# A change to a kernel

A Trainium2 kernel in raw Bass. Each change is traced through the code before it is run; then its result is given, and at the end why.

## The inputs

From the reference program:

~~~python
D_MODEL = 1024
BATCH = 1
SEQ = 256
DEPTH = 1
GRID_W = 64
CTX_LEN = 256
CONV_WIDTH = D_MODEL // 2
RET_HEADS = 4
RET_HEAD_DIM = (D_MODEL - CONV_WIDTH) // RET_HEADS
RET_WIDTH = RET_HEADS * RET_HEAD_DIM
MIX_WIDTH = CONV_WIDTH + RET_WIDTH
RET_CHUNK = 128
ROPE_BASE = 10000.0
N_EXPERTS = 16
EC_CAPACITY_FACTOR = 2
D_EXPERT = 2 * D_MODEL
RMS_EPS = 1e-6
GN_EPS = 1e-6
SPLITS = (CONV_WIDTH, CONV_WIDTH, CONV_WIDTH, RET_WIDTH, RET_WIDTH, RET_WIDTH, RET_WIDTH)
IN_COLS = sum(SPLITS)
SPLIT_IDX = tuple(int(s) for s in np.cumsum(SPLITS)[:-1])
CHUNK = 64
SSM_INNER = 1024
SSM_HEAD_DIM = 64
SSM_HEADS = SSM_INNER // SSM_HEAD_DIM
SSM_GROUPS = 2
SSM_STATE = 128
SSM_CONV = 4
SSM_CONV_DIM = SSM_INNER + 2 * SSM_GROUPS * SSM_STATE
LRU_WIDTH = 1024
LRU_BLOCKS = 16
LRU_BLOCK = LRU_WIDTH // LRU_BLOCKS
LRU_CONV = 4
LRU_C = 8.0
FFN_DIM = 3072
FFN_CONV = 3
N_BRANCHES = 2
N_IN = SSM_INNER + SSM_CONV_DIM + SSM_HEADS + 2 * LRU_WIDTH + N_BRANCHES * D_MODEL
def setup_inputs(seed=0):
    out = dict(first_inputs(seed))
    for name, value in second_inputs(seed + 1).items():
        if name != "x":
            out[name + "_2"] = value
    for name, value in third_inputs(seed + 2).items():
        if name != "x":
            out[name + "_3"] = value
    return out
def setup_inputs(seed=0):
    import zlib
    import numpy as np
    out = dict(_drawn_inputs(seed))
    spreads = {}
    factors = {'ssm_conv_b_2': 2.713,
     'lru_br_2': 8.0,
     'lru_bi_2': 8.0,
     'gate_b_2': 8.0,
     'ffn_conv_b_2': 3.191,
     'norm_gain_3': 5.452,
     'final_gain_3': 2.838,
     'rel_bias_3': 4.76,
     'gla_b_up_3': 5.438,
     'gla_norm_gain_3': 8.0,
     'swa_sinks_3': 8.0}
    for name, (base, spread) in spreads.items():
        noise = np.random.default_rng([zlib.crc32(name.encode()), seed]).standard_normal(out[name].shape)
        drawn = base * np.exp(spread * noise) if base else spread * noise
        out[name] = __import__('jax').numpy.asarray(drawn.astype(out[name].dtype))
    for name, factor in factors.items():
        out[name] = (out[name] * factor).astype(out[name].dtype)
    return out
~~~

## The kernel

This version passes the check below. Parts that the changes do not touch are left out, as marked.

~~~python
import math
from contextlib import ExitStack
from collections import namedtuple
import numpy as np
import concourse.bass as bass
from concourse import mybir
from concourse.alu_op_type import AluOpType as ALU
F32 = mybir.dt.float32
F32R = mybir.dt.float32r
U32 = mybir.dt.uint32
ACT = mybir.ActivationFunctionType
AXX = mybir.AxisListType.X
P = 128
# ... lines 14 to 16 left out
TT = SEQ // P
EPS = 1e-6
HEADS1 = 4
# ... lines 20 to 25 left out
REL_BUCKETS, REL_EXACT, REL_DIST = 32, 16, 128
AH = 8
TOEP = 383
TPITCH = 384
RING = 4
BLK = 4096
UNITS = 4
ADA_BLOCKS = 12
D1_UNITS = 28 + 8
D1_BLOCKS = D1_UNITS // UNITS
EXP_BLOCKS = 12
IN2, OUT2 = 53, 8
EVEN3, ODD3 = 23, 20
# ... lines 39 to 48 stand in the diff
          ("conv_w", 12), ("conv_b", 4), ("decay", 8), ("ret_norm_g", 4), ("b_router", 16), ("w_router", 128),
          ("mix_pre", 8), ("mix_post", 8), ("ssm_conv_w", 48), ("ssm_conv_b", 12), ("dt_bias", 1), ("a_log", 1),
          ("ssm_d", 8), ("ssm_norm", 8), ("lru_conv_w", 32), ("lru_conv_b", 8), ("lru_br", 8), ("lru_bi", 8),
          ("lru_lam", 8), ("gate_b", 16), ("ffn_pre", 8), ("ffn_post", 8), ("ffn_conv_w", 144), ("ffn_conv_b", 48),
          ("norm_gain", 16), ("final_gain", 8), ("gla_b_up", 2), ("gla_gain", 1), ("sinks", 8), ("rel", 8),
          ("gla_w_up", 256)]
SHARED = [("ident", 128), ("tok", 2), ("tok_rev", 2), ("half", 2)]
EARLY = [("swap", 128), ("cos_c", 256), ("sin_c", 256), ("cos_t", 128), ("sin_t", 128), ("row_rev", 256), ("row", 256)]
LATE = [("ssd_reset", 256), ("chunk_rows", 256), ("head_rows", 16), ("causal", 384), ("gla_reset", 256), ("gla_mask", 128)]
START = [("buckets", 2 * TOEP), ("ahead", 512), ("behind", 512)]
# ... lines 59 to 68 left out
START_AT, START_COLS = offsets(START)
# ... lines 70 to 74 left out
SEMS = """dense_sb ring_used dense_mm xc_ready lru_in ri_sig ri_mm cs_ready ssd_tr xbc_silu cb_mm ssd_sb cb_ready xs_tr
lmask_ready seg_ready bc_mm xdt_ready m_ready ya_pair ssd_y ya_sq ya_sum w_high x_ready dt_in dt_soft xbc_conv
lam_ready th_ready ly_gelu lru_neg lru_root seg_exp z_silu g_sig ya_gated ya_inv ya_rstd conv_step ffn_gelu
# ... lines 78 to 96 stand in the diff
def tile_count(name, k):
    return IN_AT[name][0] + k + 1
def ada_block(b):
    return FIRST.index(("ada", b))
def d1_block(unit):
    return FIRST.index(("dense", unit // UNITS))
# ... lines 103 to 106 left out
def conv_taps(dve, nc, link, out, src, w, bias, taps):
    link(nc.vector.tensor_scalar(out, src, w[:, taps - 1:taps], bias, ALU.mult, ALU.add))
    for s in range(1, taps):
        last = nc.vector.scalar_tensor_tensor(out=out[:, s:SEQ], in0=src[:, 0:SEQ - s], scalar=w[:, taps - 1 - s:taps - s],
                                              in1=out[:, s:SEQ], op0=ALU.mult, op1=ALU.add)
# ... lines 112 to 114 left out
def spread(ap, axis, n):
    a = ap.unsqueeze(axis)
    shape = list(a.shape)
    shape[axis] = n
    return a.broadcast_to(shape)
def program(nc, d, out):
    ctx = ExitStack()
    with ctx:
# ... lines 123 to 132 left out
        B = [ctx.enter_context(nc.psum_tensor(f"bank{i}", [P, 512], F32)) for i in range(8)]
# ... lines 134 to 146 left out
        def par(name, a=None, b=None):
            at, n = P_AT[name]
            return params[:, at + (0 if a is None else a):at + (n if b is None else b)]
        def con(name):
            at, n = C_AT[name]
            return consts[:, at:at + n]
        def tiles(a, n):
            return U[:, a * SEQ:(a + n) * SEQ]
# ... lines 155 to 158 left out
        def start_con(name):
            at, n = START_AT[name]
            return STARTERS[:, at:at + n]
# ... lines 162 to 177 left out
        MOD = small(256, 96).rearrange("p (n s) -> p n s", s=2)
        A1 = small(352, 16).rearrange("p (s k) -> p s k", s=2)
        A2 = small(368, 8)
        G1P = small(376, 8)
        G2P = small(384, 8)
        LG = small(392, 8)
        LT = small(400, 8)
        WFB = small(408, 16).rearrange("p (t h) -> p t h", t=TT)
# ... lines 186 to 204 left out
        STARTERS = tiles(16, 7)[:, 0:START_COLS]
        KQ = tiles3(16, 8)
        VX = tiles(24, 4).rearrange("p (t c) -> p t c", t=TT)
        KC = tiles(28, 4).rearrange("p (t h c) -> p t h c", t=TT, h=HEADS1)
# ... lines 209 to 211 left out
        DM_ = tiles(60, 8).rearrange("p (h m n) -> p h m n", h=HEADS1, m=TT)
        QFB = tiles3(68, 8)
        ROT = tiles(76, 4)
# ... lines 215 to 221 stand in the diff
        HT, HT_HIGH = (tiles(i, 8).rearrange("p (t c) -> p t c", t=TT) for i in (0, 60))
        XS = tiles(8, 17).rearrange("p (k j) -> p k j", k=KT)
        SEL = tiles(25, 4).rearrange("p (t j) -> p t j", t=TT)
# ... lines 225 to 262 left out
        def tensor_dense2(pe, dense_unit, unit, act, pu, base=None, first=True, last=True):
# ... lines 264 to 275 left out
        def tensor_block2(pe, mm, dense_unit, column_sum, column_sums):
# ... lines 277 to 311 left out
            def spread_decay(h):
# ... lines 313 to 317 left out
                mm(bank[:, SEQ:SSD_LEN], con("chunk_rows")[:, P:2 * P], lm[:, P:SEQ]).then_inc(s.bc_mm, 1)
# ... lines 319 to 362 left out
        def scalar_loop2(act, fn, units_done, first, rounds, between=None):
            mids = units_done[0]
            with act.Fori(0, rounds) as r:
                n = 0
                for j in range(ROUND):
# ... lines 368 to 374 left out
                    fn(U[:, bass.ds(at, SEQ)], B[(PU2 + unit) % 4][:, 0:SEQ], ACT.Copy).then_inc(s.dense_sb, 1)
                    blk, sub = d2_block(unit + AHEAD2), unit % UNITS
                    act.wait_ge(ring_loaded[blk % RING], r * 16 + uses(blk))
                    fn(w_high[:, (D1_UNITS + unit) % HIGHS, :], unit_weights(blk, sub), ACT.Copy).then_inc(s.w_high, 1)
# ... lines 379 to 381 left out
        def scalar_block2(act, fn, link, square, squares_of_x, root, unit_done, units_done, weight_high, split_high, splits_passed):
            def copy2(unit, dst, tile=None):
# ... lines 384 to 386 left out
                fn(dst, B[(PU2 + unit) % 4][:, 0:SEQ], ACT.Copy).then_inc(s.dense_sb, 1)
# ... lines 388 to 405 left out
            for k in range(KT):
# ... lines 407 to 411 left out
                fn(tiles(I_OF[k], 1), bank[:, SEQ:2 * SEQ], ACT.Sigmoid, bias=par("lru_bi", k, k + 1)).then_inc(s.ri_sig, 1)
# ... lines 413 to 422 left out
            def decay(h):
                act.wait_ge(s.seg_ready, h + 1)
                fn(SEG[h % 3], SEG[h % 3], ACT.Exp).then_inc(s.seg_exp, 1)
# ... lines 426 to 436 left out
            def gates(first):
                for k in (first, first + 1):
                    fn(GATE[:, k, :], GATE[:, k, :], ACT.Sigmoid, bias=par("gate_b", k, k + 1)).then_inc(s.g_sig, 1)
# ... lines 440 to 469 left out
            def activate(r, j):
# ... lines 471 to 474 left out
                if 7 <= j < 15:
                    act.wait_ge(s.act_full, r * 8 + tile_count("ffn", j - 7))
                    fn(rounded["work"][:, bass.ds(r * (ROUND * SEQ) + 2 * (j - 7) * SEQ, SEQ)],
                       U[:, bass.ds(r * (8 * SEQ) + (41 + j) * SEQ, SEQ)], ACT.Copy).then_inc(s.act_high, 1)
# ... lines 479 to 667 left out
                            v.tensor_tensor(rounded["work"][:, bass.ds(low, SEQ)], U[:, bass.ds(low, SEQ)],
                                            rounded["work"][:, bass.ds(high, SEQ)], ALU.subtract).then_inc(s.act_low, 1)
# ... lines 670 to 701 left out
        def bias_block(kind):
            toep = d["toep"]
# ... lines 704 to 837 left out
        def scalar_block3(act, fn, link, squares_of_x, root, unit_done, weight_high, split_high):
# ... lines 839 to 885 left out
            for h in range(4):
                act.wait_ge(s.o_mm, h + 1)
                fn(tiles(43 + h, 1), B[4 + h][:, 0:SEQ], ACT.Square).then_inc(s.o_sq, 1)
                fn(GO[:, h, :], B[4 + h][:, 0:SEQ], ACT.Copy).then_inc(s.o_sb, 1)
# ... lines 890 to 933 left out
        def vector_block3(dve, v, link, norm_invert, norm_to, final_norm, split_low):
# ... lines 935 to 956 left out
            v.tensor_tensor(by_chunk(KP), spread(cum[:, :, CHUNK - 1], 2, CHUNK), cum, ALU.subtract).then_inc(s.gl_left, 1)
# ... lines 958 to 980 left out
            def shift_scores(kind, scale):
                dve.wait_ge(s.bias_in, 32 * (kind + 1))
                for h in range(AH):
                    dve.wait_ge(s.lg_mm, AH * kind + h + 1)
                    v.scalar_tensor_tensor(out=LOG[:, h, :], in0=B[4 + h % 4][:, 0:3 * P], scalar=scale, in1=BIAS[:, h, :],
                                           op0=ALU.mult, op1=ALU.add).then_inc(s.lg_sb, 1)
                dve.wait_ge(s.lg_sb, AH * (kind + 1))
# ... lines 988 to 997 left out
            def normalise(kind):
                dve.wait_ge(s.lg_exp, kind + 1)
# ... lines 1000 to 1061 left out
        def _(sp):
# ... lines 1063 to 1067 left out
            ada = d["w_ada"].rearrange("(k p) n -> p k n", p=P)
# ... lines 1069 to 1115 left out
        def _(pe):
            def mm(o, lhsT, rhs, start=True, stop=True):
                return nc.tensor.matmul(o, lhsT, rhs, start=start, stop=stop)
# ... lines 1119 to 1151 left out
            def column_sum(i, k, bank=7):
                pe.wait_ge(s.norm_squared, KT * i + k + 1)
                if i and k == 0:
                    pe.wait_ge(s.norm_root, i)
                last = mm(B[bank][:, 0:SEQ], ones[:], SQ[:, k, :], k == 0, k == KT - 1)
                if k == KT - 1:
                    last.then_inc(s.norm_summed, 1)
# ... lines 1159 to 1167 stand in the diff
                arrived(slot)
                for kk in range(2):
                    k = 2 * b + kk
                    for j in range(4):
                        at = kk * DEXP + j * 512
                        last = mm(B[ADA_BANK[r]][32 * j:32 * j + 32, :], C2[:, k, :], ring[:, slot % RING, at:at + 512],
                                  k == 0, k == KT - 1)
                last.then_inc(s.ring_used, 1)
            def ada_transpose(r):
                pe.wait_ge(s.ada_sb, r + 1)
                for q in range(4):
# ... lines 1179 to 1192 stand in the diff
                for a in range(2):
                    for h in range(HEADS1):
                        for t in range(TT):
                            last = mm(B[6 + a][:, h * P:(h + 1) * P], KW[:, a, t, h * P:(h + 1) * P],
                                      VC[:, t, h * P:(h + 1) * P], t == 0, t == TT - 1)
                    last.then_inc(s.state_mm, 1)
            def scores(h):
                for m in range(TT):
                    last = mm(B[SCORE_BANK[h]][:, m * SEQ:(m + 1) * SEQ], KQR[:, h, m * P:(m + 1) * P], KQR[:, 4 + h, :])
                last.then_inc(s.score_mm, 1)
            def retention(h):
                pe.wait_ge(s.sd_ready, h + 1)
# ... lines 1205 to 1207 left out
                mm(bank, SFB[:, 0, h, :], QFB[:, h, :], False, False)
                mm(bank, SFB[:, 1, h, :], QFB[:, 4 + h, :], False, True).then_inc(s.y_mm, 1)
            pe.wait_ge(s.mod_ready, 1)
            for pu, (unit, act, t) in enumerate(DENSE1):
# ... lines 1212 to 1216 left out
                base = IN_AT[act][0] if pu in (0, TT) else None
                if t is None:
                    last = dense_unit(blk, sub, B[pu % 4], high, low, unit + 1, base)
# ... lines 1220 to 1225 stand in the diff
                            pe.wait_ge(s.toep_sb, 2)
# ... lines 1227 to 1234 stand in the diff
                        if i >= 2:
                            pe.wait_ge(s.qk_rot, i - 1)
                        mm(B[6 + i % 2][:], con("swap"), tiles(16 + 2 * i, 2)).then_inc(s.rot_mm, 1)
                if pu == STATES_AFTER:
                    context_states()
                if pu == STATES_AFTER + 1:
                    pe.wait_ge(s.state_sb, 2)
                    scores(0)
                    scores(1)
                if pu == STATES_AFTER + 2:
                    pe.wait_ge(s.qfb_ready, 1)
                    retention(0)
                    retention(1)
                if pu == STATES_AFTER + 3:
                    pe.wait_ge(s.y_sb, 2)
# ... lines 1250 to 1254 left out
                if pu == STATES_AFTER + 5:
                    pe.wait_ge(s.y_sb, 4)
                    for i in range(2):
                        mm(B[6 + i][:], ones[:], tiles(16 + 2 * i, 2)).then_inc(s.mean_mm, 1)
                if pu == STATES_AFTER + 6:
                    pe.wait_ge(s.ysq_ready, 1)
                    for i in range(2):
                        mm(B[6 + i][:], ones[:], tiles(16 + 2 * i, 2)).then_inc(s.var_mm, 1)
            for i in range(8):
                pu, unit = JOBS1 + i, 28 + i
                pe.wait_ge(s.dense_sb, pu - 3)
                blk, sub = d1_block(unit), unit % UNITS
                last = dense_unit(blk, sub, B[pu % 4], by_tile(as_r(MIX_HIGH)), by_tile(as_r(MIX)), unit + 1,
                                  base=None if i else IN_AT["mix"][0])
# ... lines 1269 to 1274 stand in the diff
            for k in range(KT):
                pe.wait_ge(s.h2_ready, k + 1)
                for t in range(TT):
                    last = mm(B[4 + t][:, 0:EXPERTS], H[:, k, t * P:(t + 1) * P], wr[:, k, :], k == 0, k == KT - 1)
            last.then_inc(s.router_mm, 1)
            pe.wait_ge(s.dense_sb, JOBS1 + 8)
            for n in range(4):
# ... lines 1282 to 1284 left out
                last.then_inc(s.ht_tr, 1)
            pe.wait_ge(s.aff_ready, 1)
            for t in range(TT):
                last = nc.tensor.transpose(B[7][0:EXPERTS, t * P:(t + 1) * P], LOGIT[:, t, :], ident)
            last.then_inc(s.aff_tr, 1)
# ... lines 1290 to 1293 left out
            pe.wait_ge(s.topk_ready, 1)
            mm(B[6][:], as_r(ONES_R[0:EXPERTS, :]), as_r(R16[0:EXPERTS, :])).then_inc(s.slot_mm, 1)
            mm(B[7][:, 0:EXPERTS], IDX4[0:EXPERTS, :], ident[0:EXPERTS, 0:EXPERTS])
            mm(B[7][:, EXPERTS:2 * EXPERTS], VAL4[0:EXPERTS, :], ident[0:EXPERTS, 0:EXPERTS]).then_inc(s.slot_mm, 1)
            pe.wait_ge(s.sel_ready, 1)
            pe.wait_ge(s.ht_low, 4)
            for k in range(KT):
                if k >= 4:
                    pe.wait_ge(s.xs_sb, k - 3)
# ... lines 1303 to 1306 left out
                last.then_inc(s.xs_mm, 1)
            pe.wait_ge(s.slots_ready, 1)
            clear(2)
            clear(3)
            pe.wait_ge(s.xs_sb, KT)
            with pe.Fori(0, EXPERTS) as e:
# ... lines 1313 to 1316 left out
                pe.wait_ge(s.xse_ready, e + 1)
# ... lines 1318 to 1327 left out
                pe.wait_ge(s.hid_ready, e + 1)
                for q in range(4):
                    last = nc.tensor.transpose(B[0][:, q * P:(q + 1) * P], HID[:, q * P:(q + 1) * P], ident)
                last.then_inc(s.hid_tr, 1)
                pe.wait_ge(s.hidt_sb, e + 1)
# ... lines 1333 to 1340 left out
                pe.wait_ge(s.selt_ready, e + 1)
                pe.wait_ge(s.y_low, e + 1)
                pe.wait_ge(s.y_high, e + 1)
# ... lines 1344 to 1346 left out
                last.then_inc(s.acc_done, 1)
            for q in range(4):
                last = mm(B[4 + q][:], ZERO[0:1, 0:P], ZERO[0:1, :], False, True)
            last.then_inc(s.acc_done, 1)
# ... lines 1351 to 1354 left out
        def _(act):
            steps = [0]
            def link(ins):
                steps[0] += 1
                ins.then_inc(s.act_step, 1)
                act.wait_ge(s.act_step, steps[0])
# ... lines 1361 to 1367 left out
            def fn(o, i, f, **kw):
                return nc.scalar.activation(o, i, f, **kw)
# ... lines 1370 to 1378 left out
            def split_high(high, full, shift=None):
# ... lines 1380 to 1382 left out
                if shift is None:
                    fn(high, full, ACT.Copy).then_inc(s.act_high, 1)
                else:
                    fn(high, full, ACT.Identity, bias=shift).then_inc(s.act_high, 1)
            def splits_passed(n):
                splits[0] += n
            def weight_high(n):
# ... lines 1390 to 1393 left out
                fn(w_high[:, n % HIGHS, :], unit_weights(blk, sub), ACT.Copy).then_inc(s.w_high, 1)
            def root(i, bank=7):
                fn(ROOT_WARM[:, i:i + 1], ones[:, 0:1], ACT.Sqrt)
                act.wait_ge(s.norm_summed, i + 1)
                fn(RS[:, i % 2, :], B[bank][:, 0:SEQ], ACT.Sqrt, scale=1.0 / DM, bias=EPS_COL).then_inc(s.norm_root, 1)
            act.dma_start(params[:], d["params"]).then_inc(s.params_in, 16)
# ... lines 1400 to 1406 stand in the diff
            link(fn(LT, par("decay"), ACT.Abs))
            link(fn(LT, LT, ACT.Exp, scale=-1.0))
            fn(LT, LT, ACT.Ln, bias=1.0).then_inc(s.decay_soft, 1)
            link(fn(LAMT, par("lru_lam"), ACT.Abs))
            link(fn(LAMT, LAMT, ACT.Exp, scale=-1.0))
            fn(LAMT, LAMT, ACT.Ln, bias=1.0).then_inc(s.lam_soft, 1)
            fn(NEGA, par("a_log"), ACT.Exp).then_inc(s.a_exp, 1)
            act.wait_ge(s.ctx_in, 16)
            for k in range(KT):
                square(k, CTXR[:, k, :])
            act.wait_ge(s.ones_ready, 2)
            root(0)
            act.wait_ge(s.x_in, 16)
# ... lines 1420 to 1425 stand in the diff
            ada_copy(0)
            for unit in range(UNITS):
                weight_high(unit)
            for k in range(KT):
# ... lines 1430 to 1451 stand in the diff
                unit_done(d1_block(unit), job_ends(unit, a, t))
                src, i = B[pu % 4][:, 0:SEQ], unit % 4
# ... lines 1454 to 1458 left out
                fn(dst, src, ACT.Copy, scale=float(P) ** -0.5 if unit < 4 else 1.0).then_inc(s.dense_sb, 1)
                if a == "x" and unit < 4:
                    weight_high(unit + UNITS)
                if a == "x" and unit == 4 and t == TT - 1:
                    for n in range(AHEAD1):
# ... lines 1464 to 1471 stand in the diff
                if pu == STATES_AFTER:
                    for a in range(2):
                        act.wait_ge(s.state_mm, a + 1)
                        fn(SFB[:, a].rearrange("p h c -> p (h c)"), B[6 + a][:], ACT.Copy).then_inc(s.state_sb, 1)
                if pu in (STATES_AFTER + 2, STATES_AFTER + 4):
                    for h in (0, 1) if pu == STATES_AFTER + 2 else (2, 3):
                        act.wait_ge(s.y_mm, h + 1)
                        fn(Y[:, h, :], B[SCORE_BANK[h]][:, 0:SEQ], ACT.Copy).then_inc(s.y_sb, 1)
                if pu == STATES_AFTER + 5:
                    act.wait_ge(s.yc_ready, 1)
                    fn(tiles(16, 4), tiles(20, 4), ACT.Square).then_inc(s.ysq_ready, 1)
                if pu == STATES_AFTER + 8:
                    act.wait_ge(s.yvar_ready, 1)
                    fn(tiles(52, 4), tiles(52, 4), ACT.Sqrt).then_inc(s.yrstd_ready, 1)
                if pu >= JOBS1 - 2:
                    split_high(MIX_HIGH[:, pu - (JOBS1 - 2), :], MIX[:, pu - (JOBS1 - 2), :])
            for k in range(2, KT):
                split_high(MIX_HIGH[:, k, :], MIX[:, k, :])
            for i in range(8):
                unit_done(d1_block(28 + i), block_ends(28 + i))
                square(i, B[(JOBS1 + i) % 4][:, 0:SEQ])
                fn(MO[:, i, :], B[(JOBS1 + i) % 4][:, 0:SEQ], ACT.Copy).then_inc(s.dense_sb, 1)
# ... lines 1494 to 1498 left out
            for k in range(KT):
                act.wait_ge(s.h2_scaled, k + 1)
                fn(H[:, k, :], H[:, k, :], ACT.Identity, bias=MOD[:, 24 + k, 0:1]).then_inc(s.h2_ready, 1)
            fn(as_r(ONES_R), ones[:], ACT.Copy)
            act.wait_ge(s.logit_shift, 1)
            fn(LOGIT, LOGIT, ACT.Exp).then_inc(s.aff_exp, 1)
            for n in range(4):
                act.wait_ge(s.ht_tr, n + 1)
                spot = slice((n % 2) * 512, (n % 2 + 1) * 512)
                fn(as_r(HT_HIGH[:, n // 2, spot]), B[n][:], ACT.Copy)
                fn(HT[:, n // 2, spot], B[n][:], ACT.Copy).then_inc(s.ht_sb, 1)
            for k in range(KT):
                act.wait_ge(s.xs_mm, k + 1)
                fn(XS[:, k, 0:EXPERTS * CAP], B[k % 4][:], ACT.Copy).then_inc(s.xs_sb, 1)
            with act.Fori(0, EXPERTS) as e:
                act.wait_ge(s.ring_used, e * EXP_BLOCKS + (EXP_BLOCK0 + 4))
                fn(SG, B[0][:], ACT.Silu).then_inc(s.silu_sb, 1)
                act.wait_ge(s.hid_tr, e + 1)
                fn(HIDT, B[0][:], ACT.Copy).then_inc(s.hidt_sb, 1)
                act.wait_ge(s.ring_used, e * EXP_BLOCKS + (EXP_BLOCK0 + 12))
                fn(YE[:, 0:512], B[2][:], ACT.Copy).then_inc(s.y_low, 1)
            act.wait_ge(s.acc_done, EXPERTS + 1)
# ... lines 1521 to 1525 left out
            last.then_inc(s.ffn_sb, 1)
# ... lines 1527 to 1532 left out
        def _(dve):
            steps = [0]
            v = nc.vector
            def link(ins):
                steps[0] += 1
                ins.then_inc(s.dve_step, 1)
                dve.wait_ge(s.dve_step, steps[0])
            def mark(ins):
                steps[0] += 1
                ins.then_inc(s.dve_step, 1)
# ... lines 1543 to 1551 left out
            def norm_invert(i):
                dve.wait_ge(s.norm_root, i + 1)
                v.reciprocal(RS[:, i % 2, :], RS[:, i % 2, :]).then_inc(s.norm_inverted, 1)
                dve.wait_ge(s.norm_inverted, i + 1)
# ... lines 1556 to 1578 left out
            def add_normed(i, src, gain):
                scaled = mark(times_rstd(i, src, src, gain, 0))
                for k in range(KT):
# ... lines 1582 to 1584 left out
                    dve.wait_ge(s.dve_step, done)
                    v.tensor_tensor(X[:, k, :], X[:, k, :], src[:, k, :], ALU.add).then_inc(s.x_ready, 1)
            v.memset(ones[:], 1.0).then_inc(s.ones_ready, 1)
            v.memset(EPS_COL, EPS).then_inc(s.ones_ready, 1)
            v.memset(small(0, KT * 32), 0.0).then_inc(s.zeros_ready, 1)
            dve.wait_ge(s.params_in, 16)
            dve.wait_ge(s.decay_soft, 1)
            v.scalar_tensor_tensor(out=LG, in0=par("decay"), scalar=0.0, in1=LT, op0=ALU.min,
                                   op1=ALU.subtract).then_inc(s.decay_ready, 1)
            def modulation(r):
                dve.wait_ge(s.ada_tr, r + 1)
                bias = par("b_ada", 16 * r, 16 * r + 16).rearrange("p (j q) -> p j q", j=4)
                v.tensor_tensor(MOD[:, 16 * r:16 * r + 16, :].rearrange("p (j q) s -> p j q s", j=4),
                                B[ADA_BANK[r] + 1][:].rearrange("p (q j m) -> p j q m", q=4, j=4)[:, :, :, 0:2],
                                spread(bias, 3, 2), ALU.add).then_inc(s.mod_ready, 1)
                dve.wait_ge(s.mod_ready, r + 1)
            def plus_one_times(o, scale, gain):
                link(v.scalar_tensor_tensor(out=o, in0=scale, scalar=1.0, in1=gain, op0=ALU.add, op1=ALU.mult))
            norm_invert(0)
            norm_invert(1)
            modulation(0)
            for a in range(2):
                plus_one_times(A1[:, a, :], MOD[:, 8:16, a], par("pre_mix_g"))
            norm_shifted(0, HC, CTXR, A1[:, 1, :], MOD[:, 0:8, 1], CTXR)
            norm_shifted(1, H, X, A1[:, 0, :], MOD[:, 0:8, 0], HH)
            dve.wait_ge(s.decay_ready, 1)
            dve.wait_ge(s.start_in, 16)
            for h in range(HEADS1):
                ramp = DM_[:, h].rearrange("p m n -> p (m n)")
                link(v.tensor_scalar(ramp, start_con("ahead"), LG[:, h:h + 1], None, ALU.mult))
                last = v.scalar_tensor_tensor(out=ramp, in0=start_con("behind"), scalar=LG[:, 4 + h:5 + h], in1=ramp,
                                              op0=ALU.mult, op1=ALU.add)
            last.then_inc(s.ramp_ready, 1)
            dve.wait_ge(s.consts_in, 16)
            dve.wait_ge(s.dense_sb, 2)
            rot = ROT.rearrange("p (t h c) -> p t h c", t=TT, h=HEADS1)
            half = P // 2
            cos = spread(con("cos_t").rearrange("p (t c) -> p t c", t=TT), 2, HEADS1)
            sin = spread(con("sin_t").rearrange("p (t c) -> p t c", t=TT), 2, HEADS1)
            ta = tiles(54, 2).rearrange("p (t h c) -> p t h c", t=TT, h=HEADS1)
            tb = tiles(56, 2).rearrange("p (t h c) -> p t h c", t=TT, h=HEADS1)
            k1, k2 = KC[:, :, :, 0:half], KC[:, :, :, half:P]
            v.tensor_tensor(rot[:, :, :, 0:half], k1, cos, ALU.mult)
            link(v.tensor_tensor(ta, k2, sin, ALU.mult))
            v.tensor_tensor(rot[:, :, :, 0:half], rot[:, :, :, 0:half], ta, ALU.subtract)
# ... lines 1630 to 1636 stand in the diff
            modulation(1)
            link(v.tensor_tensor(G1P, MOD[:, 16:24, 0], par("post_mix_g"), ALU.mult))
            dve.wait_ge(s.dense_sb, 14)
            link(v.tensor_tensor(KQR, KQ, spread(con("cos_c"), 1, 8), ALU.mult))
            for i in range(4):
                dve.wait_ge(s.rot_mm, i + 1)
                t2 = tiles3(2 * i, 2)
                link(v.tensor_tensor(t2, B[6 + i % 2][:].rearrange("p (k t) -> p k t", k=2), spread(con("sin_c"), 1, 2), ALU.mult))
                v.tensor_tensor(KQR[:, 2 * i:2 * i + 2, :], KQR[:, 2 * i:2 * i + 2, :], t2, ALU.add).then_inc(s.qk_rot, 1)
            dve.wait_ge(s.qk_rot, 4)
            v.tensor_tensor(QFB[:, 0:4, :], QFB[:, 0:4, :], KQR[:, 4:8, :], ALU.mult)
            v.tensor_tensor(QFB[:, 4:8, :], QFB[:, 4:8, :], KQR[:, 4:8, :], ALU.mult).then_inc(s.qfb_ready, 1)
            dve.wait_ge(s.dmat_ready, 1)
            for h in range(HEADS1):
# ... lines 1651 to 1659 stand in the diff
                link(v.tensor_tensor(C_[:, i, :], C_[:, i, :], XI_[:, i, :], ALU.mult))
                w = par("conv_w", 3 * i, 3 * i + 3)
                o, u = grid(XI_[:, i, :]), grid(C_[:, i, :])
                link(v.tensor_scalar(XI_[:, i, :], C_[:, i, :], w[:, 1:2], par("conv_b", i, i + 1), ALU.mult, ALU.add))
# ... lines 1664 to 1667 left out
            def convolution_gate(i):
                dve.wait_ge(s.dense_sb, JOBS1 - 3 + i)
                v.tensor_tensor(MIX[:, i, :], XI_[:, i, :], B_[:, i, :], ALU.mult).then_inc(s.act_full, 1)
            convolution(0)
            dve.wait_ge(s.y_sb, 4)
            for i in range(2):
                dve.wait_ge(s.mean_mm, i + 1)
                last = v.scalar_tensor_tensor(out=tiles(20 + 2 * i, 2), in0=B[6 + i][:], scalar=-1.0 / P, in1=tiles(16 + 2 * i, 2),
                                              op0=ALU.mult, op1=ALU.add)
            last.then_inc(s.yc_ready, 1)
            convolution(1)
            for i in range(2):
                dve.wait_ge(s.var_mm, i + 1)
                link(v.tensor_scalar(tiles(52 + 2 * i, 2), B[6 + i][:], 1.0 / P, EPS, ALU.mult, ALU.add))
            v.reciprocal(tiles(52, 4), tiles(52, 4)).then_inc(s.yvar_ready, 1)
            convolution(2)
            convolution(3)
            dve.wait_ge(s.yrstd_ready, 1)
# ... lines 1686 to 1690 left out
            dve.wait_ge(s.g_silu, 1)
            for h in range(HEADS1):
                v.scalar_tensor_tensor(out=MIX[:, 4 + h, :], in0=YC[:, h, :], scalar=par("ret_norm_g", h, h + 1),
# ... lines 1694 to 1699 stand in the diff
            norm_invert(3)
            for k in range(KT):
                times_rstd(3, H, X, A2, k).then_inc(s.h2_scaled, 1)
            v.memset(ZERO[0:1, :], 0.0)
            v.memset(XS[:, :, EXPERTS * CAP:], 0.0)
            dve.wait_ge(s.router_mm, 1)
            v.tensor_tensor(LOGIT[:, 0, :], B[4][:, 0:EXPERTS], par("b_router"), ALU.add)
            link(v.tensor_tensor(LOGIT[:, 1, :], B[5][:, 0:EXPERTS], par("b_router"), ALU.add))
            link(v.tensor_reduce(RMAX, LOGIT, AXX, ALU.max))
            v.tensor_tensor(LOGIT, LOGIT, spread(RMAX, 2, EXPERTS), ALU.subtract).then_inc(s.logit_shift, 1)
            dve.wait_ge(s.aff_exp, 1)
            link(v.tensor_reduce(RSUM, LOGIT, AXX, ALU.add))
            link(v.reciprocal(RSUM, RSUM))
            v.tensor_tensor(LOGIT, LOGIT, spread(RSUM, 2, EXPERTS), ALU.mult).then_inc(s.aff_ready, 1)
            dve.wait_ge(s.aff_tr, 1)
# ... lines 1715 to 1723 left out
            v.tensor_tensor(as_r(R16[0:e16, :].rearrange("p (e c) -> p e c", e=e16)), spread(IDXF[0:e16, :], 1, e16),
                            spread(ident[0:e16, 0:e16], 2, CAP), ALU.mult)
            v.tensor_copy(IDX4[0:e16, :].rearrange("p (j c) -> p j c", j=4), spread(IDXF[0:e16, :], 1, 4))
            v.tensor_copy(VAL4[0:e16, :].rearrange("p (j c) -> p j c", j=4), spread(VAL[0:e16, :], 1, 4)).then_inc(s.topk_ready, 1)
            dve.wait_ge(s.slot_mm, 1)
            for t in range(TT):
                last = v.tensor_scalar(as_r(SEL[:, t, :]), B[6][:], con("tok")[:, t:t + 1], None, ALU.is_equal)
            last.then_inc(s.sel_ready, 1)
            dve.wait_ge(s.slot_mm, 2)
            v.tensor_copy(small(460, 32), B[7][:, 0:32]).then_inc(s.slots_ready, 1)
            dve.wait_ge(s.xs_sb, KT)
            dve.wait_ge(s.slots_ready, 1)
            v.tensor_copy(XSE, XS[:, :, 0:CAP]).then_inc(s.xse_ready, 1)
            with dve.Fori(0, EXPERTS) as e:
                dve.wait_ge(s.ring_used, e * EXP_BLOCKS + (EXP_BLOCK0 + 8))
                dve.wait_ge(s.silu_sb, e + 1)
                v.tensor_tensor(HID, SG, B[1][:], ALU.mult).then_inc(s.hid_ready, 1)
                v.tensor_copy(XSE, XS[:, :, bass.ds(e * CAP + CAP, CAP)]).then_inc(s.xse_ready, 1)
                v.tensor_scalar(SELT, con("row"), SLOT_TOK[:, bass.ds(e, 1)], SLOT_GATE[:, bass.ds(e, 1)],
                                ALU.is_equal, ALU.mult).then_inc(s.selt_ready, 1)
                dve.wait_ge(s.ring_used, e * EXP_BLOCKS + (EXP_BLOCK0 + 12))
                v.tensor_copy(YE[:, 512:1024], B[3][:]).then_inc(s.y_high, 1)
            dve.wait_ge(s.ffn_sb, 1)
# ... lines 1747 to 1750 left out
def bucket_table():
# ... lines 1752 to 1757 left out
    for kind, limit in enumerate((P, SEQ)):
        row = np.where((dist >= 0) & (dist < limit), bucket, REL_BUCKETS)
        out[row, kind, np.arange(TOEP)] = 1.0
    return out.reshape(P, 2 * TOEP)
def const_table():
# ... lines 1763 to 1782 left out
    rel = n[None, None, :] - pos[:, :, None]
# ... lines 1784 to 1799 left out
def kernel(**inputs):
# ... lines 1801 to 1882 left out
    d["toep"] = nc.dram_tensor("bias_diagonals", (2 * AH, P, TPITCH), F32).ap()
# ... lines 1884 to 1887 left out
~~~

## The check

Each version is built for the chip and then run in the instruction-level simulator with its race detector on. The run must end, and the outputs must be finite and agree with the reference within bounds. A version can fail by a data race, a semaphore race, a deadlock, NaN or inf, wrong values, a read of memory that it has not written, or a refusal by the build. The simulator fills memory that was never written with NaN and refuses most reads of bytes that still belong to an earlier tile. The race detector takes semaphore waits and drains, with what follows from them, as order. Queue order serves between TensorE's matmuls and transposes, except in the row-tile case below; on another engine it does not order a compute instruction's write after an earlier compute instruction's read, whatever the distance. It also counts as data races, when nothing orders them, two engines on one PSUM bank and 32-partition quadrant, reads included; two matmuls from different row tiles of one tiling mode into one bank and quadrant; and two Pool instructions in which different Q7 cores both read or both write the same 16 partitions, the cores being counted from each operand's start partition. A wait on an engine's compute instruction covers its earlier compute instructions. Most reads of SBUF or PSUM bytes last written under another tensor's name are refused, padding included.

## Change 1, to the kernel above

~~~diff
--- before.py
+++ after.py
@@ -39,10 +39,9 @@
 D2_LAYERS = (IN2, 8, 8, 8, 2 * FT, 8 * 3, EVEN3, 8, ODD3, 8)
 D2_UNITS = sum(D2_LAYERS)
 D2_BLOCKS = D2_UNITS // UNITS
-FIRST = ([("ada", b) for b in range(4)]
-         + [("dense", 0), ("dense", 1), ("ada", 4), ("ada", 5), ("ada", 6), ("dense", 2), ("ada", 7), ("ada", 8)]
-         + [("dense", 3), ("ada", 9), ("ada", 10), ("dense", 4), ("ada", 11)]
-         + [("dense", b) for b in range(5, D1_BLOCKS)])
+FIRST = ([("ada", b) for b in range(4)] + [("dense", 0), ("ada", 4), ("ada", 5)]
+         + [(kind, b + (5 if kind == "ada" else 0)) for b in range(1, 7) for kind in ("dense", "ada")]
+         + [("dense", b) for b in range(7, D1_BLOCKS)])
 EXP_BLOCK0 = len(FIRST)
 D2_BLOCK0 = EXP_BLOCK0 + EXPERTS * EXP_BLOCKS
 PARAMS = [("cc", 16), ("b_ada", 48), ("pre_mix_g", 8), ("post_mix_g", 8), ("pre_ffn_g", 8), ("post_ffn_g", 8),
@@ -78,19 +77,19 @@
 act_full act_high a_exp late_in lam_soft act_low bias_in lg_sb lg_mm lg_ready pt_sb pt_tr ao_mm gl_mm kp_ready
 kp_tr att_mm bv_tr kpt_ready att_ready bv_sb bqh_ready kv_mm st_ready o_mm o_sq o_sb o_sum o_mean lg_shift lg_exp
 gl_in gl_soft gl_b gl_exp gl_left eg_silu oa_var o_rstd out_ready out_stored w_low ht_sb ht_low norm_squared
-norm_root norm_summed ones_ready ada_sb ada_tr c_ready consts_in start_in toep_mm kw_ready qk_rot state_mm
-score_mm sd_ready y_mm mod_ready toep_sb rot_mm state_sb qfb_ready y_sb mean_mm ysq_ready var_mm h2_ready
-router_mm ht_tr aff_ready aff_tr topk_ready slot_mm sel_ready xs_sb xs_mm slots_ready xse_ready hid_ready hid_tr
-hidt_sb selt_ready y_low y_high acc_done act_step params_in ctx_in x_in zeros_ready decay_soft toep_stored
-ramp_ready dmat_ready xi_ready g_silu yc_ready yvar_ready yrstd_ready h2_scaled logit_shift aff_exp silu_sb
-ffn_sb dve_step norm_inverted decay_ready""".split()
+norm_root norm_summed ada_sb ada_tr c_ready ones_ready consts_in kw_ready qk_rot state_mm score_mm sd_ready y_mm
+mod_ready start_in toep_mm toep_sb rot_mm state_sb qfb_ready y_sb mean_mm ysq_ready var_mm h2_ready router_mm
+ht_tr aff_ready aff_tr topk_ready slot_mm sel_ready xs_sb xs_mm slots_ready xse_ready hid_ready hid_tr hidt_sb
+selt_ready y_low y_high acc_done act_step params_in ctx_in x_in zeros_ready decay_soft toep_stored ramp_ready
+dmat_ready xi_ready g_silu yc_ready yvar_ready yrstd_ready h2_scaled logit_shift aff_exp silu_sb ffn_sb dve_step
+norm_inverted decay_ready""".split()
 DENSE1 = ([(0, "ctx", t) for t in range(TT)] + [(u, "x", None) for u in range(4)]
           + [(4, a, t) for a in ("ctx", "x") for t in range(TT)] + [(u, "x", None) for u in range(8, 28)])
 JOBS1 = len(DENSE1)
 SCORE_BANK = (6, 7, 6, 7)
 ADA_BANK = (0, 4, 4)
 STATES_AFTER = JOBS1 - 12
-ADA_AFTER = {9: (4, 5, 6), 13: (7, 8), 17: (9, 10), 21: (11,)}
+ADA_AFTER = {5: (4, 5), 9: (6,), 13: (7,), 17: (8,), 21: (9,), 25: (10,), 29: (11,)}
 INPUTS = [("ctx", 8), ("x", 8), ("mix", 8), ("in2", 8), ("lru", 8), ("ssm", 8), ("merged", 8), ("up", 8), ("ffn", FT),
           ("even", 8), ("even_out", 8), ("odd", 8), ("odd_out", 8)]
 IN_AT, _ = offsets(INPUTS)
@@ -215,7 +214,7 @@
         KW = SQ[:, :, :].rearrange("p (s t x) n -> p s t (x n)", s=2, t=TT)
         SFB = tiles(76, 4).rearrange("p (s h c) -> p s h c", s=2, h=HEADS1)
         TW = tiles(36, 3).rearrange("p (h j) -> p h j", j=TPITCH)
-        ADA = tiles(52, 2), tiles(48, 2), tiles(50, 2)
+        ADA = tiles(52, 2), tiles(48, 2), tiles(60, 2)
         Y, YC = tiles3(16, 4), tiles3(20, 4)
         MIX, MO = tiles3(8, 8), tiles3(28, 8)
         R4 = tiles3(52, 4)
@@ -1159,9 +1158,6 @@
             def column_sums(i, bank=7):
                 for k in range(KT):
                     column_sum(i, k, bank)
-            pe.wait_ge(s.ones_ready, 1)
-            column_sums(0)
-            column_sums(1)
             def ada_block_product(n):
                 r, b = n // 4, n % 4
                 slot = ada_block(n)
@@ -1179,14 +1175,15 @@
                     last = nc.tensor.transpose(B[ADA_BANK[r] + 1][:, q * P:(q + 1) * P], ADA[r][:, q * P:(q + 1) * P], ident)
                 last.then_inc(s.ada_tr, 1)
             pe.wait_ge(s.c_ready, 1)
-            for b in range(4):
-                ada_block_product(b)
+            pe.wait_ge(s.ones_ready, 1)
+            ada_block_product(0)
+            ada_block_product(1)
+            column_sums(0)
+            ada_block_product(2)
+            column_sums(1)
+            ada_block_product(3)
             pe.wait_ge(s.consts_in, 16)
             ada_transpose(0)
-            pe.wait_ge(s.start_in, 16)
-            for kind in range(2):
-                mm(B[4 + kind][0:AH, 0:TOEP], par("rel")[0:REL_BUCKETS + 1, :],
-                   start_con("buckets")[0:REL_BUCKETS + 1, kind * TOEP:(kind + 1) * TOEP]).then_inc(s.toep_mm, 1)
             def context_states():
                 pe.wait_ge(s.kw_ready, 2)
                 pe.wait_ge(s.qk_rot, 4)
@@ -1220,6 +1217,11 @@
                 else:
                     last = dense_tokens(blk, sub, UNITS, t, B[pu % 4], high, low, unit + 1, base)
                 last.then_inc(s.ring_used if job_ends(unit, act, t) else s.dense_mm, 1)
+                if pu == 1:
+                    pe.wait_ge(s.start_in, 16)
+                    for kind in range(2):
+                        mm(B[4 + kind][0:AH, 0:TOEP], par("rel")[0:REL_BUCKETS + 1, :],
+                           start_con("buckets")[0:REL_BUCKETS + 1, kind * TOEP:(kind + 1) * TOEP]).then_inc(s.toep_mm, 1)
                 if pu in ADA_AFTER:
                     for b in ADA_AFTER[pu]:
                         if b == 4:
@@ -1227,8 +1229,8 @@
                         if b == 8:
                             pe.wait_ge(s.ada_sb, 2)
                         ada_block_product(b)
-                if pu in (14, 22):
-                    ada_transpose(1 if pu == 14 else 2)
+                if pu == 14:
+                    ada_transpose(1)
                 if pu in (15, 16, 17):
                     pe.wait_ge(s.dense_sb, 14)
                     for i in {15: (0, 1), 16: (2,), 17: (3,)}[pu]:
@@ -1269,6 +1271,8 @@
                 last.then_inc(s.ring_used if block_ends(unit) else s.dense_mm, 1)
                 if i:
                     column_sum(2, i - 1)
+                if i == 1:
+                    ada_transpose(2)
             column_sum(2, KT - 1)
             column_sums(3)
             wr = par("w_router").rearrange("p (k e) -> p k e", k=KT)
@@ -1400,7 +1404,6 @@
             act.dma_start(CTXR, d["ctx"]).then_inc(s.ctx_in, 16)
             act.dma_start(X[:, :, :], d["x"]).then_inc(s.x_in, 16)
             act.dma_start(consts[:, 0:SHARED_COLS + EARLY_COLS], d["consts"]).then_inc(s.consts_in, 16)
-            act.dma_start(STARTERS, d["starters"]).then_inc(s.start_in, 16)
             act.wait_ge(s.params_in, 16)
             act.wait_ge(s.zeros_ready, 1)
             fn(C2[:, :, 0:2], par("cc").rearrange("p (k m) -> p k m", m=2), ACT.Silu).then_inc(s.c_ready, 1)
@@ -1420,6 +1423,7 @@
             for k in range(KT):
                 square(k, X[:, k, :])
             root(1)
+            act.dma_start(STARTERS, d["starters"]).then_inc(s.start_in, 16)
             def ada_copy(r):
                 act.wait_ge(s.ring_used, ada_block(4 * r + 3) + 1)
                 fn(ADA[r], B[ADA_BANK[r]][:], ACT.Copy).then_inc(s.ada_sb, 1)
@@ -1430,22 +1434,6 @@
                 split_high(CTXR[:, k, :], HC[:, k, :], MOD[:, k, 1:2])
             for k in range(KT):
                 split_high(HH[:, k, :], H[:, k, :], MOD[:, k, 0:1])
-            for kind in range(2):
-                act.wait_ge(s.toep_mm, kind + 1)
-                fn(TW[0:AH, kind, 0:TOEP], B[4 + kind][0:AH, 0:TOEP], ACT.Copy).then_inc(s.toep_sb, 1)
-            act.wait_ge(s.toep_sb, 2)
-            for kind in range(2):
-                act.dma_start(d["toep"][kind * AH:(kind + 1) * AH, :, 0:TOEP],
-                              spread(TW[0:AH, kind, 0:TOEP], 1, P)).then_inc(s.toep_stored, 16)
-            act.wait_ge(s.consts_in, 16)
-            act.wait_ge(s.ramp_ready, 1)
-            fn(tiles(60, 8), tiles(60, 8), ACT.Exp).then_inc(s.dmat_ready, 1)
-            for h in range(HEADS1):
-                fn(QFB[:, h, :], con("row"), ACT.Exp, scale=LG[:, h:h + 1], bias=LG[:, h:h + 1])
-                fn(QFB[:, 4 + h, :], con("row_rev"), ACT.Exp, scale=LG[:, 4 + h:5 + h])
-                fn(WFB[:, :, h], con("tok_rev"), ACT.Exp, scale=LG[:, h:h + 1])
-                last = fn(WFB[:, :, 4 + h], con("tok"), ACT.Exp, scale=LG[:, 4 + h:5 + h])
-            last.then_inc(s.xi_ready, 1)
             for pu, (unit, a, t) in enumerate(DENSE1):
                 if unit == 12:
                     act.wait_ge(s.toep_stored, 32)
@@ -1464,8 +1452,26 @@
                         weight_high(8 + n)
                 if unit >= 8:
                     weight_high(unit + AHEAD1)
-                if pu in (13, 21):
+                if pu in (13, JOBS1 - 1):
                     ada_copy(1 if pu == 13 else 2)
+                if pu == 1:
+                    for kind in range(2):
+                        act.wait_ge(s.toep_mm, kind + 1)
+                        fn(TW[0:AH, kind, 0:TOEP], B[4 + kind][0:AH, 0:TOEP], ACT.Copy).then_inc(s.toep_sb, 1)
+                    act.wait_ge(s.toep_sb, 2)
+                    for kind in range(2):
+                        act.dma_start(d["toep"][kind * AH:(kind + 1) * AH, :, 0:TOEP],
+                                      spread(TW[0:AH, kind, 0:TOEP], 1, P)).then_inc(s.toep_stored, 16)
+                    act.wait_ge(s.ramp_ready, 1)
+                if pu == 6:
+                    act.wait_ge(s.consts_in, 16)
+                    fn(tiles(60, 8), tiles(60, 8), ACT.Exp).then_inc(s.dmat_ready, 1)
+                if 6 <= pu < 6 + HEADS1:
+                    h = pu - 6
+                    fn(QFB[:, h, :], con("row"), ACT.Exp, scale=LG[:, h:h + 1], bias=LG[:, h:h + 1])
+                    fn(QFB[:, 4 + h, :], con("row_rev"), ACT.Exp, scale=LG[:, 4 + h:5 + h])
+                    fn(WFB[:, :, h], con("tok_rev"), ACT.Exp, scale=LG[:, h:h + 1])
+                    fn(WFB[:, :, 4 + h], con("tok"), ACT.Exp, scale=LG[:, 4 + h:5 + h]).then_inc(s.xi_ready, 1)
                 if pu == STATES_AFTER - 1:
                     act.wait_ge(s.dense_sb, pu + 1)
                     fn(tiles(36, 4), tiles(36, 4), ACT.Silu).then_inc(s.g_silu, 1)
@@ -1630,7 +1636,7 @@
             v.tensor_tensor(rot[:, :, :, half:P], k1, sin, ALU.mult)
             link(v.tensor_tensor(tb, k2, cos, ALU.mult))
             link(v.tensor_tensor(rot[:, :, :, half:P], rot[:, :, :, half:P], tb, ALU.add))
-            dve.wait_ge(s.xi_ready, 1)
+            dve.wait_ge(s.xi_ready, HEADS1)
             for a in range(2):
                 v.tensor_tensor(KW[:, a].rearrange("p t (h c) -> p t h c", h=HEADS1), rot,
                                 spread(WFB[:, :, 4 * a:4 * a + 4], 3, P), ALU.mult).then_inc(s.kw_ready, 1)
@@ -1651,9 +1657,6 @@
                 dve.wait_ge(s.score_mm, h + 1)
                 dm = DM_[:, h].rearrange("p m n -> p (m n)")
                 v.tensor_tensor(dm, B[SCORE_BANK[h]][:], dm, ALU.mult).then_inc(s.sd_ready, 1)
-            modulation(2)
-            plus_one_times(A2, MOD[:, 32:40, 0], par("pre_ffn_g"))
-            link(v.tensor_tensor(G2P, MOD[:, 40:48, 0], par("post_ffn_g"), ALU.mult))
             grid = lambda ap: ap.rearrange("p (r w) -> p r w", w=64)
             def convolution(i):
                 dve.wait_ge(s.dense_sb, JOBS1 - 7 + i)
@@ -1694,6 +1697,9 @@
                                        in1=G_[:, h, :], op0=ALU.mult, op1=ALU.mult).then_inc(s.act_full, 1)
             for k in range(1, KT):
                 split_low(MIX[:, k, :], MIX_HIGH[:, k, :])
+            modulation(2)
+            plus_one_times(A2, MOD[:, 32:40, 0], par("pre_ffn_g"))
+            link(v.tensor_tensor(G2P, MOD[:, 40:48, 0], par("post_ffn_g"), ALU.mult))
             norm_invert(2)
             dve.wait_ge(s.dense_sb, JOBS1 + 8)
             add_normed(2, MO, G1P)
~~~

### Trace

1. The hunks, in the diff's order.
 - `FIRST`: new order of the weight blocks in the four-slot ring.
 - `SEMS`: names reordered.
 - `ADA_AFTER`: ada blocks 4 to 11 move to pu 5, 9, 13, 17, 21, 25, 29; PSUM bank 4.
 - `ADA[2]`: `tiles(50, 2)` becomes `tiles(60, 2)`.
 - TensorE prologue: column sums (bank 7) go between ada products (bank 0); the bucket matmuls (banks 4, 5) move to pu 1.
 - `ada_transpose(2)` (bank 5): from pu 22 to i == 1 of the mix loop.
 - ScalarE: the `STARTERS` DMA moves after `root(1)`; the `TW` copy and store move to pu 1; the decay exponentials move to pu 6..9 with four `xi_ready` increments; `ada_copy(2)` moves to pu 29.
 - VectorE: waits `xi_ready` for `HEADS1`; `modulation(2)`, `A2` and `G2P` move after the MIX splits.

2. `FIRST` by index: ada0-3 are 0-3, d0 4, a4 5, a5 6, d1 7, a6 8, d2 9, a7 10, d3 11, a8 12, d4 13, a9 14, d5 15, a10 16, d6 17, a11 18, d7 19, d8 20. The length is 21, as before, so `EXP_BLOCK0` stands. `DENSE1` has 2+4+4+20 = 30 jobs. Block d0 ends at pu 5, d1 at 9, d2 at 13, d3 at 17, d4 at 21, d5 at 25, d6 at 29. `ADA_AFTER` puts a4, a5 after pu 5, a6 after 9, and so on to a11 after 29. TensorE therefore consumes blocks exactly in `FIRST` order, and each absolute `ring_used` value matches.

3. Can `weight_high` stall on a block whose slot is not free? d1 (index 7) reuses a3's slot, freed before pu 0. From d3 on, block d(b) reuses the slot of d(b-2). At unit u with lead A the needed unit is at most u+A-5, so a lead up to 5 asks only for finished units. Leads 6 and 7 need jobs that TensorE can still run. A lead of 8 would stop ScalarE at pu 18 before `state_sb`, which TensorE waits for at pu 19. `AHEAD1` is in a left-out line. The pattern `weight_high(unit + UNITS)` issued only after its unit is done fits a small buffer, but does not prove it; nothing printed shows a lead of 8.

4. Semaphore names: `ones_ready`, `start_in`, `toep_mm`, `kw_ready` and the rest of the old tail all appear once in the new tail. No name used by the code is lost.

5. Prologue on TensorE. ScalarE raises `c_ready` before any square, so the first wait is met. `ada_block_product(0)` and (1) need only ring data. `column_sums(0)` needs the squares of CTXR; `root(0)` then gives `norm_root` 1, for which `column_sum(1, 0)` waits. No cycle arises. Bank 0's groups stay open while bank 7 is written; `start` clears one bank only, as the Trainium skill's PSUM page states, so bank 0 keeps its sums. The `ones` tile is guarded by `pe.wait_ge(s.ones_ready, 1)`.

6. `STARTERS` lies in tiles 16-22, as does `KQ`. ScalarE's x jobs from pu 2 may write there. Are the readers finished? The buckets are read by TensorE after pu 1, and ScalarE waits `toep_mm` at pu 1. VectorE reads `ahead` and `behind` for the ramps, and ScalarE's pu 1 branch ends with `act.wait_ge(s.ramp_ready, 1)`. Both readers are closed before pu 2. The DMA itself is issued before every `start_in` wait can matter; VectorE's ramp waits `start_in` and depends on no dense job.

7. Banks 4 and 5 at pu 1: ScalarE copies them out with `toep_sb`. TensorE's block 4 comes after pu 5 and waits `toep_sb` 2, and bank 5 is next written by `ada_transpose(1)`. The deadlock question: ScalarE at pu 1 waits for TensorE's bucket matmuls, which wait only `start_in`. This resolves.

8. `TW` in tiles 36-38 is read by the store DMA. `act.wait_ge(s.toep_stored, 32)` at unit 12 remains after the store at pu 1, so the wait still follows its DMA.

9. Decay at pu 6..9. `consts_in` is waited at pu 6, `ramp_ready` already at pu 1; VectorE's ramp follows `decay_ready`, so `LG` is complete. VectorE, after `dense_sb` 2, blocks on `xi_ready` 4, which ScalarE gives at pu 9. Do pu 2..9 need VectorE? The printed VectorE stream has no dense-1 work after `norm_shifted` and before `xi_ready` beyond ramps and rotation, and `toep_sb` comes from ScalarE. After pu 9 the `kw_ready` increments follow, long before TensorE's wait at pu 18. All four `xi_ready` increments are ScalarE's, in order, and the fourth covers every `WFB` and `QFB` write.

10. Accumulation r = 1 runs in bank 4 from pu 5 to pu 13. Dense jobs use banks 0-3, and rotations, states and scores use 6 and 7, so it is undisturbed. `ada_copy(1)` at pu 13 waits `ring_used` 11, the value after a7. Block 8 at pu 17 waits `ada_sb` 2, so bank 4's reader is done. r = 2 then holds bank 4 to pu 29, still without another printed user.

11. `ada_copy(2)` at pu 29 waits `ring_used` 19, which TensorE reaches after pu 29 and a11, before the mix loop. Tiles 60-61 are `DM_` head 0, last read by `retention(0)` at pu 20. TensorE's increment for a11 comes after it, so the overwrite is ordered. Does `MIX_HIGH` or another live buffer sit in tiles 60-61? ScalarE has written `MIX_HIGH[:, 0]` at pu 28. Its placement is in left-out lines and cannot be decided here. `HT_HIGH` also sits at 60, but is written after `ht_tr`, later than the transpose.

12. `ada_transpose(2)` at i == 1 waits `ada_sb` 3, already given. Bank 5 was read by `modulation(1)`, which precedes VectorE's `act_full` and splits that the mix matmuls need. The router writes banks 4 and 5 only after `h2_ready`, hence after `modulation(2)`.

13. VectorE order: all MIX lows, then `modulation(2)` waiting `ada_tr` 3. TensorE's mix i = 0 and 1 need those lows, which are already issued, so there is no cycle. `A2` is used after `norm_invert(3)`, `MOD[:, 24 + k]` by ScalarE after `h2_scaled`, and `G2P` later still. The removed early wait on `ada_tr` 3 also ordered VectorE after pu 22's work. The convolutions keep `dense_sb`, and the Y steps keep `y_sb`, `mean_mm` and `var_mm`.

14. No fault follows from printed lines. The riskiest new access is the write of `ADA[2]` over `DM_`, closed by `act.wait_ge(s.ring_used, ada_block(4 * r + 3) + 1)` against the retention reads. What stays open is the unseen place of `MIX_HIGH` and the value of `AHEAD1`. The forecast is a pass.

Verdict before the run: it passes the check (chance of passing: 80 in 100).

### Result

The version passed the check.

## Why change 1 passed

A near version failed with a data race:

~~~text
RaceCondition: Single-core race (core 0)
WRITE(work) without proper synchronization with prior op READ(work) which is DVE instruction #48, but this WRITE is only synchronized with DVE instructions through #41.
Prior Instruction I-9122 : DVE TensorScalarPtr out=[dt.float32@work_set+16896:[[20480, 128], [1, 512]]] in=[dt.float32@work_set+4862:[[20480, 128], [1, 512]], dt.float32@small_set+395:[[844, 128], [1, 1]]] op0=AluOpType.mult reverse0=False op1=AluOpType.bypass reverse1=False apply_transpose=False is_tensor_scalar_addr=False is_scalar_tensor_tensor=False is_tensor_tensor_scan=False negate_second_output=False  update:S[dve_step]++1
[cut]
~~~

From that version to this one (the hunks that bear on the fault; 6 others are left out):

~~~diff
--- before.py
+++ after.py
@@ -1461,7 +1455,15 @@
                 if pu in (13, JOBS1 - 1):
                     ada_copy(1 if pu == 13 else 2)
+                if pu == 1:
+                    for kind in range(2):
+                        act.wait_ge(s.toep_mm, kind + 1)
+                        fn(TW[0:AH, kind, 0:TOEP], B[4 + kind][0:AH, 0:TOEP], ACT.Copy).then_inc(s.toep_sb, 1)
+                    act.wait_ge(s.toep_sb, 2)
+                    for kind in range(2):
+                        act.dma_start(d["toep"][kind * AH:(kind + 1) * AH, :, 0:TOEP],
+                                      spread(TW[0:AH, kind, 0:TOEP], 1, P)).then_inc(s.toep_stored, 16)
+                    act.wait_ge(s.ramp_ready, 1)
                 if pu == 6:
                     act.wait_ge(s.consts_in, 16)
-                    act.wait_ge(s.ramp_ready, 1)
                     fn(tiles(60, 8), tiles(60, 8), ACT.Exp).then_inc(s.dmat_ready, 1)
                 if 6 <= pu < 6 + HEADS1:
~~~

The tightest place is the reuse of tiles 16-22. `STARTERS` lies there and so does `KQ`, while VectorE's ramps read `start_con("ahead")` and `start_con("behind")`. The change puts those ramps beside ScalarE's dense jobs. What keeps it right is `act.wait_ge(s.ramp_ready, 1)` at the end of the `pu == 1` branch: `ramp_ready` rises on the last ramp instruction, and ScalarE's x jobs begin at pu 2. The kernel before the change had the same wait ahead of its `DENSE1` loop.

In the near version that wait stood under `pu == 6`, after pu 2 to 5. Its message names DVE #48, which reads `work_set+4862`: 16 × 256 + 766, the start of `ahead` after the 2 × 383 columns of `buckets`. The scalar at `small_set+395` is `LG` column 3, and the output at 16896 = 66 × 256 is head 3 of `DM_`, so #48 is the last head's first ramp instruction. The writer is cut from the message; likely it is a ScalarE copy of an x job into `KQ`.

The rule comes from the check and the message: a write needs a semaphore path after another engine's read. The Trainium skill likewise calls engines unsynchronized.

On a chip. No chip run of this version is shown, and a pass in the simulator leaves that open.

The trace in hindsight. The forecast was right, and step 6 decided it: it named the overlap of `STARTERS` with `KQ` and closed it with the `ramp_ready` wait at pu 1. Step 14 ranked `ADA[2]` over `DM_` as riskier; that pair is closed as stated.

Step 3 is false in "From d3 on, block d(b) reuses the slot of d(b-2)": d8 has index 20 and follows index 16, which is a10; the rule holds for d3 to d7. Its "Leads 6 and 7 need jobs that TensorE can still run" is false for 7: at pu 23 (unit 21) ScalarE would ask for unit 28 in d7, whose slot d5 frees only at pu 25, while TensorE after pu 24 waits for `ysq_ready`, which ScalarE raises later in its own pu 23 pass.

Step 3 rested on the unseen `AHEAD1`, step 11 on the unseen place of `MIX_HIGH`. The pass shows that neither breaks this version in the check: no deadlock, no reported race. The destination of the pu 2 to 5 copies is also left out.

To carry over. When a wait is moved into a job loop, list every buffer whose reuse it guarded and place it before the first job that overwrites one, not merely before the instruction that consumes its result.
